# A change to a kernel

A Trainium2 kernel in raw Bass. Each change is traced through the code before it is run; then its result is given, and at the end why.

## The inputs

From the reference program:

~~~python
D_MODEL = 1024
BATCH = 1
SEQ = 256
DEPTH = 2
DEC_BATCH = 8
DEC_SEQ = 8
PAST_LEN = 2048
PAGE_SIZE = 128
RET_HEADS = 8
RET_DK = D_MODEL // 2 // RET_HEADS
RET_DV = 2 * RET_DK
RET_CHUNK = 128
MOBA_HEADS = 8
MOBA_HD = D_MODEL // 2 // MOBA_HEADS
MOBA_BLOCK = 256
MOBA_TOPK = 3
MOBA_QCHUNK = 128
ROPE_THETA = 10000.0
D_INNER = 2 * D_MODEL
SSM_HEAD_DIM = 64
SSM_HEADS = D_INNER // SSM_HEAD_DIM
SSM_GROUPS = 8
D_STATE = 128
CONV_W = 4
CONV_DIM = D_INNER + 2 * SSM_GROUPS * D_STATE
SSD_CHUNK = 128
MOE_GROUPS = 4
MOE_EXPERTS_PER_GROUP = 4
N_EXPERTS = MOE_GROUPS * MOE_EXPERTS_PER_GROUP
MOE_TOPK = 2
EXPERT_FF = D_MODEL // 2
MOE_TOKEN_BLOCK = 1024
NORM_EPS = 1e-6
EVEN_IN = 2 * RET_HEADS * RET_DK + 2 * RET_HEADS * RET_DV + 3 * MOBA_HEADS * MOBA_HD
EVEN_OUT = RET_HEADS * RET_DV + MOBA_HEADS * MOBA_HD
ODD_IN = D_INNER + CONV_DIM + SSM_HEADS
F32 = jnp.float32
kernel_name = "hybrid_retention_moba_ssd_hmoe_step"
~~~

The reference program's inputs, by name, type and shape:

~~~text
x_prompt: float32 [1, 256, 1024]
x_sample: float32 [8, 8, 1024]
state_ret: float32 [1, 8, 8, 64, 128]
cache_k: float32 [1, 160, 128, 8, 64]
cache_v: float32 [1, 160, 128, 8, 64]
page_table: int32 [8, 16]
state_ssm: float32 [1, 8, 32, 64, 128]
state_conv: float32 [1, 8, 3, 4096]
norm_mix: float32 [2, 1024]
norm_ffn: float32 [2, 1024]
w_in_even: float32 [1, 1024, 4608]
w_out_even: float32 [1, 1536, 1024]
q_norm: float32 [1, 64]
k_norm: float32 [1, 64]
w_in_odd: float32 [1, 1024, 6176]
conv_w: float32 [1, 4, 4096]
conv_b: float32 [1, 4096]
dt_bias: float32 [1, 32]
a_log: float32 [1, 32]
d_skip: float32 [1, 32]
ssd_norm: float32 [1, 2048]
w_out_odd: float32 [1, 2048, 1024]
w_router_group: float32 [2, 1024, 4]
w_router_expert: float32 [2, 1024, 16]
w_expert_gate: float32 [2, 16, 1024, 512]
w_expert_up: float32 [2, 16, 1024, 512]
w_expert_down: float32 [2, 16, 512, 1024]
~~~

## The kernel

This version passes the check below. Parts that the changes do not touch are left out, as marked.

~~~python
from contextlib import ExitStack
import numpy as np
import concourse.bass as bass
from concourse import mybir
F32 = mybir.dt.float32
I32 = mybir.dt.int32
ALU = mybir.AluOpType
ACT = mybir.ActivationFunctionType
AX_X = mybir.AxisListType.X
P = 128
D_MODEL, SEQ, DEC_BATCH, DEC_SEQ, PAST_LEN, PAGE = 1024, 256, 8, 8, 2048, 128
KC = D_MODEL // P
# ... lines 13 to 29 left out
CAP = 96
ST = CAP // 32
# ... lines 32 to 35 left out
def shape_constants():
# ... lines 37 to 65 left out
    before = np.broadcast_to(np.arange(8)[None, :] < np.arange(8)[:, None], (P, 8, 8))
    out = dict(cos=cos, sin=sin, dmat=dmat, kdec=by_tile(kdec), qdec=qdec, stdec=stdec, bmask=bmask, maskp=maskp,
               masks=masks, before=before, causal=ok, earlier=np.triu(np.ones((P, P)), 1),
               number=(CAP * np.arange(N_EXPERTS) + 1)[None, :].repeat(P, 0), ident=np.eye(P), ones=np.ones((P, P)))
    return {k: np.ascontiguousarray(v).astype(f) for k, v in out.items()}
class Own:
    def __init__(self, eng, sem, start=0):
        self.eng, self.sem, self.base, self.n, self.others = eng, sem, start, 0, []
# ... lines 74 to 80 left out
        for sem, value in self.others:
# ... lines 82 to 91 left out
def build(nc, d):
    with ExitStack() as ctx:
# ... lines 94 to 96 left out
        def sem(name):
            if name not in sems:
                sems[name] = ctx.enter_context(nc.semaphore(name))
            return sems[name]
# ... lines 101 to 157 left out
        def load_slot(sp, s, src, cols=None):
            k = src.shape[0] // P
            dst = ring[:, s, 0:k * src.shape[1]].rearrange("p (k n) -> p k n", k=k)
            sp.dma_start(dst, src.rearrange("(k p) n -> p k n", p=P)).then_inc(sem(f"slot{s}_loaded"), 16)
        def slot_loaded(pe, s, use):
            pe.wait_ge(sem(f"slot{s}_loaded"), 16 * use)
        def even_weights(sp):
            for n, c in enumerate(EVEN_COLS):
                if n >= N_SLOTS:
                    sp.wait_ge(sem("proj_done"), 3 * (n - N_SLOTS + 1))
                load_slot(sp, n % N_SLOTS, d["w_in_even"][0][:, c:c + 512])
        def norm_act(act, own, k, ready):
            ready(act)
            own.step_to(act.activation(sq_all, hT[:, :, :].rearrange("p a b -> p (a b)"), ACT.Square), sem("norm_sq"), k + 1)
            act.wait_ge(sem("norm_sum"), k + 1)
            own.step_to(act.activation(rs_all, bank[0][:, 0:NT], ACT.Sqrt, bias=eps[:, :], scale=1.0 / D_MODEL),
                       sem("norm_root"), k + 1)
        def norm_pe(pe, k):
            pe.wait_ge(sem("norm_sq"), k + 1)
            for c in range(KC):
                mm = pe.matmul(bank[0][:, 0:NT], ones[:, :], sq_all[:, NT * c:NT * c + NT], start=(c == 0), stop=(c == KC - 1))
            mm.then_inc(sem("norm_sum"), 1)
        def norm_dve(dve, own, k, gain):
            own(dve.memset(xnT[:, :, NT:NTP], 0.0))
            dve.wait_ge(sem("norm_root"), k + 1)
            own(dve.reciprocal(rs_all, rs_all))
            own.settle()
            for c in range(KC):
                ins = dve.scalar_tensor_tensor(out=xnT[:, c, 0:NT], in0=hT[:, c, :], scalar=gain[:, c:c + 1],
                                               in1=rs_all, op0=ALU.mult, op1=ALU.mult)
                if c < KC - 1:
                    own(ins)
            own.step_to(ins, sem("xn_ready"), k + 1)
        def transpose_x_pe(pe):
            pe.wait_ge(sem("x_loaded"), 48)
            pe.wait_ge(sem("consts_loaded"), 16 * N_CONSTS)
            for c in range(KC):
                for t, n in ((0, P), (1, P), (2, NS)):
                    mm = pe.transpose(bank[c][:, P * t:P * t + n], x_tok[0:n, t, P * c:P * c + P], ident[0:n, 0:n])
                mm.then_inc(sem("x_turned"), 1)
        def transpose_x_dve(dve, own):
            for c in range(KC):
                dve.wait_ge(sem("x_turned"), c + 1)
                own.step_to(dve.tensor_copy(hT[:, c, :], bank[c][:, 0:NT]), sem("h_ready"), c + 1)
            own.settle()
        PROJ_BANKS = 4
        def even_proj_pe(pe):
            pe.wait_ge(sem("xn_ready"), 1)
            idx = 0
            for n in range(7):
                slot_loaded(pe, n % N_SLOTS, n // N_SLOTS + 1)
                for t in range(3):
                    if idx >= PROJ_BANKS:
                        pe.wait_ge(sem("proj_taken"), idx - PROJ_BANKS + 1)
                    b = bank[1 + idx % PROJ_BANKS]
                    for k in range(KC):
                        mm = pe.matmul(b[:, :], xnT[:, k, P * t:P * t + P], slot_k[n % N_SLOTS][:, k, :],
                                       start=(k == 0), stop=(k == KC - 1))
                    mm.then_inc(sem("proj_done"), 1)
                    idx += 1
            for c in range(8):
                n = 7 + c // 4
                slot_loaded(pe, n % N_SLOTS, n // N_SLOTS + 1)
                pe.wait_ge(sem("proj_taken"), idx - PROJ_BANKS + 1)
                b = bank[1 + idx % PROJ_BANKS]
                for k in range(KC):
                    mm = pe.matmul(b[:, 0:NT], slot_k[n % N_SLOTS][:, k, P * (c % 4):P * (c % 4) + P], xnT[:, k, 0:NT],
                                   start=(k == 0), stop=(k == KC - 1))
                mm.then_inc(sem("proj_done"), 1)
                idx += 1
        def even_proj_act(act, own):
            dests = [(q_tok[x], 0) for x in ("rq", "rk", "mq", "mk", "mv", "rv")] + [(q_tok["rv"], 512)]
            roots = {2: 0, 3: 1}
            idx = 0
            for n, (dst, c0) in enumerate(dests):
                for t in range(3):
                    act.wait_ge(sem("proj_done"), idx + 1)
                    own.step_to(act.copy(dst[:, t, c0:c0 + 512], bank[1 + idx % PROJ_BANKS][:, :]), sem("proj_taken"), idx + 1)
                    idx += 1
            for i in range(2):
                act.wait_ge(sem("qk_sums"), i + 1)
                own.step_to(act.activation(small[:, 24 * i:24 * i + 24], small[:, 24 * i:24 * i + 24], ACT.Sqrt,
                                          bias=eps[:, :], scale=1.0 / HD), sem("qk_roots"), i + 1)
            act.wait_ge(sem("x_loaded"), 48 + 16 * 16)
            for c in range(8):
                act.wait_ge(sem("proj_done"), idx + 1)
                own.step_to(act.activation(catT[:, c, :], bank[1 + idx % PROJ_BANKS][:, 0:NT], ACT.Silu), sem("proj_taken"), idx + 1)
                idx += 1
        def heads(x):
            return x.rearrange("p t (h e) -> p t h e", h=HEADS)
        def even_rope_dve(dve, own):
            H2 = HD // 2
            over = lambda table: table.unsqueeze(2).to_broadcast([P, 3, HEADS, table.shape[2]])
            def rope(x, k):
                xh, a, b = heads(x), heads(rope_a), heads(rope_b)
                own.settle()
                own(dve.tensor_tensor(a, xh, over(cos[:, :, :]), ALU.mult))
                own(dve.tensor_tensor(b[:, :, :, 0:H2], xh[:, :, :, H2:HD], over(sin[:, :, 0:H2]), ALU.mult))
                own(dve.tensor_tensor(b[:, :, :, H2:HD], xh[:, :, :, 0:H2], over(sin[:, :, H2:HD]), ALU.mult))
                own.settle()
                own.step_to(dve.tensor_tensor(x, rope_a, rope_b, ALU.add), sem("roped"), k)
            def head_sums(x, i):
                own.settle()
                own(dve.tensor_tensor(rope_a, x, x, ALU.mult))
                own.settle()
                own.step_to(dve.tensor_reduce(small[:, 24 * i:24 * i + 24].rearrange("p (t h) -> p t h", t=3),
                                             heads(rope_a), AX_X, ALU.add), sem("qk_sums"), i + 1)
                own.settle()
            def qk_norm(x, i, gain):
                dve.wait_ge(sem("qk_roots"), i + 1)
                r = small[:, 24 * i:24 * i + 24]
                own(dve.reciprocal(r, r))
                own.settle()
                own(dve.tensor_tensor(heads(x), heads(x), r.rearrange("p (t h) -> p t h", t=3).unsqueeze(3)
                                      .to_broadcast([P, 3, HEADS, HD]), ALU.mult))
                own.settle()
                own(dve.tensor_tensor(heads(x), heads(x), gain[:, :].unsqueeze(1).unsqueeze(1)
                                      .to_broadcast([P, 3, HEADS, HD]), ALU.mult))
            dve.wait_ge(sem("proj_taken"), 3)
            rope(q_tok["rq"], 1)
            dve.wait_ge(sem("proj_taken"), 6)
            rope(q_tok["rk"], 2)
            dve.wait_ge(sem("proj_taken"), 9)
            head_sums(q_tok["mq"], 0)
            dve.wait_ge(sem("proj_taken"), 12)
            head_sums(q_tok["mk"], 1)
            qk_norm(q_tok["mq"], 0, qg)
            rope(q_tok["mq"], 3)
            qk_norm(q_tok["mk"], 1, kg)
            rope(q_tok["mk"], 4)
            own.step_to(dve.tensor_tensor(q_dec[0:NS, :].rearrange("p (h e) -> p h e", h=HEADS),
                                         heads(q_tok["rq"])[0:NS, 2, :, :],
                                         qdec[:, :].unsqueeze(2).to_broadcast([NS, HEADS, HD]), ALU.mult), sem("roped"), 5)
            own.settle()
        TURNS = [("rq", j) for j in range(4)] + [("rk", j) for j in range(4)] + [("mq", j) for j in range(4)] \
            + [("dec", 0)] + [("mk", j) for j in range(4)]
        TURN_OF = {"rq": (1, rqT), "rk": (2, rkT), "mq": (3, mqT), "mk": (4, mkT)}
        def even_turn_pe(pe):
            for r, (x, j) in enumerate(TURNS):
                if r >= 2:
                    pe.wait_ge(sem("turn_taken"), r - 1)
                b = bank[5 + r % 2]
                if x == "dec":
                    pe.wait_ge(sem("roped"), 5)
                    for jj in range(4):
                        mm = pe.transpose(b[:, NS * jj:NS * jj + NS], q_dec[0:NS, P * jj:P * jj + P], ident[0:NS, 0:NS])
                else:
                    pe.wait_ge(sem("roped"), 5)
                    for t, n in ((0, P), (1, P), (2, NS)):
                        mm = pe.transpose(b[:, P * t:P * t + n], q_tok[x][0:n, t, P * j:P * j + P], ident[0:n, 0:n])
                mm.then_inc(sem("turned"), 1)
        def even_turn_act(act, own):
            act.wait_ge(sem("proj_done"), 29)
            for r, (x, j) in enumerate(TURNS):
                act.wait_ge(sem("turned"), r + 1)
                b = bank[5 + r % 2]
                if x == "dec":
                    ins = act.copy(qdT, b[:, 0:4 * NS].rearrange("p (j t) -> p j t", j=4))
                else:
                    if x == "mk" and j == 0:
                        act.wait_ge(sem("turned"), 13)
                    ins = act.copy(TURN_OF[x][1][:, j, :], b[:, 0:NT])
                own.step_to(ins, sem("turn_taken"), r + 1)
        def rows(h):
            return slice(HD * (h % 2), HD * (h % 2) + HD)
        def retention_pe(pe):
            rv, rk = q_tok["rv"], q_tok["rk"]
# ... lines 325 to 580 left out
        before = part(2432, 8, 8, of=xn_flat)
# ... lines 582 to 901 left out
        x_in = part(5120, KC, CAP, of=arena), part(5888, KC, CAP, of=arena)
# ... lines 903 to 949 left out
        def gate_rows_act(act, l):
            act.wait_ge(sem("gate_turned"), l + 1)
            act.copy(gate_T[0:16, :], bank[0][0:16, 0:NT]).then_inc(sem("gates_moved"), 1)
            act.wait_ge(sem("gates_moved"), 33 * l + 1)
            act.dma_start(gate_dram[l], gate_T[0:16, :]).then_inc(sem("gates_moved"), 16)
            act.wait_ge(sem("gates_moved"), 33 * l + 17)
            act.dma_start(gates, gate_dram[l].rearrange("e n -> (e n)").rearrange("(a m) -> a m", a=1)
                          .to_broadcast([P, N_EXPERTS * NT]).rearrange("p (e n) -> p e n", e=N_EXPERTS))\
                .then_inc(sem("gates_moved"), 16)
# ... lines 959 to 1070 left out
        def experts_act(act, l):
            def turn(e, par, half, first=False, last=False):
                if not last:
                    for f in range(FC):
                        act.wait_ge(sem("gu_ready"), 4 * e + f + 1 + UP * l)
                        wait_pos(act, "hid_done", 4 * e + f - 1 + UP * l)
                        act.activation(sil[:, f % 2, :], bank[1 + f % 2][:, 0:NT], ACT.Silu).then_inc(sem("sil_done"), 1)
            over_experts(act, None, turn, 0)
# ... lines 1079 to 1102 left out
        def few_pe(pe, l):
            E = N_EXPERTS * l
            def turn_x(e, par):
                pe.wait_ge(sem(f"x{par}_rows"), 128 * l + 16 * (e // 2 + 1))
                for half in range(2):
# ... lines 1108 to 1111 left out
                    for c in range(4):
                        mm = pe.transpose(bank[half][:, CAP * c:CAP * c + CAP], x_rows[0:CAP, par, P * (4 * half + c):P * (4 * half + c) + P],
                                          ident[0:CAP, 0:CAP])
# ... lines 1115 to 1165 left out
        def few_act(act, l):
            E = N_EXPERTS * l
            def load_x(e):
# ... lines 1169 to 1171 left out
                act.dma_start(x_rows[0:CAP, par, :], x_dram[CAP * e:CAP * e + CAP, :]).then_inc(sem(f"x{par}_rows"), 16)
            def take_x(e):
                act.wait_ge(sem("xs_turned"), 2 * (E + e) + 1)
                act.copy(x_in[e % 2][:, 0:4, :], bank[0][:, 0:4 * CAP].rearrange("p (k n) -> p k n", k=4)).then_inc(sem("x_in_a"), 1)
# ... lines 1176 to 1178 left out
            def take_y(e, s):
                n = ST * (E + e) + s
                act.wait_ge(sem("down_done"), DN * l + 8 * e + (3, 6, 8)[s])
                if s < 2:
                    wait_pos(act, f"y{e % 2}_stored", 64 * (8 * l + e // 2))
                act.copy(y_rows[:, e % 2, s, :], bank[6][:, 0:256]).then_inc(sem("y_taken_a"), 1)
            def store_y(e):
                n = ST * (E + e + 1)
                act.wait_ge(sem("y_taken_a"), (n + 1) // 2)
                act.wait_ge(sem("y_taken_d"), n // 2)
                for c in range(4):
                    act.dma_start(y_dram[CAP * e:CAP * e + CAP, 256 * c:256 * c + 256].rearrange("(s r) n -> r s n", s=ST),
                                  y_rows[pair_rows(c), e % 2, :, :]).then_inc(sem(f"y{e % 2}_stored"), 16)
            act.wait_ge(sem("rows_moved"), 192 * l + 96)
            load_x(0)
            load_x(1)
            take_x(0)
            load_x(2)
            for e in range(N_EXPERTS):
                for s in range(ST):
                    silu(e, s)
                if e + 1 < N_EXPERTS:
                    take_x(e + 1)
                if e + 3 < N_EXPERTS:
                    load_x(e + 3)
                for s in range(ST):
                    if (ST * (E + e) + s) % 2 == 0:
                        take_y(e, s)
                store_y(e)
            act.sem_inc(sem("gates_moved"), 33)
            act.sem_inc(sem("sil_done"), UP - ST * N_EXPERTS)
        def few_dve(dve, own, l):
            E = N_EXPERTS * l
            hi, lo = r1[7:9]
            g_hi, g_lo = r1[0:2]
            def step(ins):
                own(ins)
                own.settle()
            def take_x(e):
                dve.wait_ge(sem("xs_turned"), 2 * (E + e) + 2)
                dve.tensor_copy(x_in[e % 2][:, 4:8, :], bank[1][:, 0:4 * CAP].rearrange("p (k n) -> p k n", k=4)).then_inc(sem("gu_done"), 1)
            def hidden(e, s):
                dve.wait_ge(sem("sil_done"), UP * l + ST * e + s + 1)
                dve.tensor_tensor(hid_s[:, s, :], sil_s[:, s, :], bank[2 + s][:, P:2 * P], ALU.mult).then_inc(sem("hid_done"), 1)
            def take_hidden(e):
                dve.wait_ge(sem("hid_turned"), HT * l + e + 1)
                dve.tensor_copy(hid_t, bank[5][:, 0:ST * P].rearrange("p (s n) -> p s n", s=ST)).then_inc(sem("hid_t_set"), 1)
            def take_y(e, s):
                dve.wait_ge(sem("down_done"), DN * l + 8 * e + (3, 6, 8)[s])
                if s < 2:
                    wait_pos(dve, f"y{e % 2}_stored", 64 * (8 * l + e // 2))
                dve.tensor_copy(y_rows[:, e % 2, s, :], bank[7][:, 0:256]).then_inc(sem("y_taken_d"), 1)
            for at, g in ((hi, g_hi), (lo, g_lo)):
                step(dve.tensor_tensor(r16, place, at.to_broadcast([P, 3, 16]), ALU.is_equal))
                step(dve.tensor_tensor(r16, r16, gate_tok, ALU.mult))
                step(dve.tensor_reduce(g, r16, AX_X, ALU.add))
            take_x(0)
            for e in range(N_EXPERTS):
                for s in range(ST):
                    hidden(e, s)
                if e + 1 < N_EXPERTS:
                    take_x(e + 1)
                take_hidden(e)
                for s in range(ST):
                    if (ST * (E + e) + s) % 2 == 1:
                        take_y(e, s)
            dve.sem_inc(sem("acc_done"), DN - KC)
            dve.wait_ge(sem("rows_moved"), 192 * l + 192)
            for t, n in TILES:
                step(dve.tensor_scalar(y_pick[0:n, 0, t, :], y_pick[0:n, 0, t, :], g_hi[0:n, t, :], None, ALU.mult))
                own.step_to(dve.scalar_tensor_tensor(out=y_pick[0:n, 0, t, :], in0=y_pick[0:n, 1, t, :], scalar=g_lo[0:n, t, :],
                                                     in1=y_pick[0:n, 0, t, :], op0=ALU.mult, op1=ALU.add), sem("gu_done"), UP * l + N_EXPERTS + t + 1)
            for c in range(KC):
                dve.wait_ge(sem("hid_turned"), HT * l + N_EXPERTS + c + 1)
                dve.tensor_tensor(hT[:, c, :], hT[:, c, :], bank[c % 4][:, 0:NT], ALU.add).then_inc(sem("acc_done"), 1)
            dve.wait_ge(sem("acc_done"), DN * l + DN)
            own.settle()
            dve.sem_inc(sem("gu_done"), UP - N_EXPERTS - 3)
            dve.sem_inc(sem("hid_done"), UP - ST * N_EXPERTS)
        def moe_pool(pool, l):
            pool.wait_ge(sem("route_step"), 5 * l + 5)
            pool.wait_ge(sem("moved_taken"), MOVES * (l + 1))
            if l == 0:
                pool.wait_ge(sem("x_loaded"), 48 + 16 * 16)
            for c in range(2):
                for t, n in TILES:
                    pool.indirect_dma_start(x_dram, bass.IndirectOffsetOnAxis(slot_i[0:n, c, t:t + 1], 0), xn_tok[0:n, t, :], None)\
                        .then_inc(sem("rows_moved"), 16)
            for par in range(2):
                pool.wait_ge(sem(f"y{par}_stored"), 512 * (l + 1))
            for c in range(2):
                for t, n in TILES:
                    pool.indirect_dma_start(y_pick[0:n, c, t, :], None, y_dram, bass.IndirectOffsetOnAxis(slot_i[0:n, c, t:t + 1], 0))\
                        .then_inc(sem("rows_moved"), 16)
        def moe_pe(pe, l):
# ... lines 1274 to 1280 stand in the diff
                experts_pe(pe, l)
                pe.sem_inc(sem("xs_turned"), 2 * N_EXPERTS)
                pe.sem_inc(sem("hid_turned"), HT)
        def moe_act(act, own, l):
# ... lines 1285 to 1291 stand in the diff
                gate_rows_act(act, l)
                experts_act(act, l)
                for par in range(2):
                    act.sem_inc(sem(f"x{par}_rows"), 128)
                    act.sem_inc(sem(f"y{par}_stored"), 512)
                act.sem_inc(sem("x_in_a"), N_EXPERTS)
                act.sem_inc(sem("y_taken_a"), ST * N_EXPERTS // 2)
# ... lines 1299 to 1305 stand in the diff
            with dve.Else():
                experts_dve(dve, l)
                dve.sem_inc(sem("dve_steps"), few_steps)
                dve.wait_ge(sem("rows_moved"), 192 * l + 192)
                dve.sem_inc(sem("hid_t_set"), N_EXPERTS)
                dve.sem_inc(sem("y_taken_d"), ST * N_EXPERTS // 2)
        def expert_piece(sp, l, e, par, q):
            w = d[["w_expert_gate", "w_expert_up", "w_expert_down"][q]][l][bass.ds(e, 1)].rearrange("a k n -> (a k) n")
            load_slot(sp, 3 * par + q, w)
        def experts_sp(sp, l):
            with sp.Fori(1, N_EXPERTS // 2) as i:
                for par in range(2):
                    e = 2 * i + par
                    sp.wait_ge(sem("gu_ready"), 4 * e - 4 + UP * l)
                    expert_piece(sp, l, e, par, 0)
                    expert_piece(sp, l, e, par, 1)
                    sp.wait_ge(sem("down_done"), 8 * e - 8 + DN * l)
                    expert_piece(sp, l, e, par, 2)
        y_tok = part(0, 3, D_MODEL)
        def finish_pe(pe, ready):
            ready(pe)
            for t, n in ((0, P), (1, P), (2, NS)):
                for half in range(2):
                    b = bank[2 * t + half]
                    for c in range(4):
                        mm = pe.transpose(b[0:n, P * c:P * c + P], hT[:, 4 * half + c, P * t:P * t + n], ident[:, :])
                    mm.then_inc(sem("y_turned"), 1)
        def finish_act(act, own):
            for t, n in ((0, P), (1, P), (2, NS)):
                for half in range(2):
                    act.wait_ge(sem("y_turned"), 2 * t + half + 1)
                    own(act.copy(y_tok[0:n, t, 512 * half:512 * half + 512], bank[2 * t + half][0:n, :]))
                own.settle()
                dst = d["y_prompt"][0][P * t:P * t + P, :] if t < 2 else d["y_sample"].rearrange("b t n -> (b t) n")
                act.dma_start(dst, y_tok[0:n, t, :]).then_inc(sem("y_stored"), 16)
            act.wait_ge(sem("y_stored"), 48)
        half1, half3 = ring[:, 1, SLOT // 2:], ring[:, 3, SLOT // 2:]
        slots45 = ring[:, 4:6, :].rearrange("p a b -> p (a b)")
        RAW = 3 + SEQ + DEC_BATCH * (3 + DEC_SEQ)
        raw = part(0, 4, RAW)
        conv = part(1400, 2, NT)
        xc = part(2040, 2, 4, NT)
        xdt, xtl = part(4600, 3, 256), part(5368, 3, 256)
        b_tok = part(6136, 3, D_STATE)
        cb = part(7544, TRI)
        cs_rows = part(7992, 2, 4, NT)
        wts = part(10552, 4, TRI)
        y_sb, y_sq, y_rs = part(12344, 2, NT), part(12984, 2, NT), part(13624, NT)
        tails = part(14000, 32, 27)
        p_st = part(14864, 2, 256)
        cin_tok = part(9800, 4096)
        dt_v, dt_e, dt_w, dt_l, dt_m, dt, cs, tail, dtl = (part(10552 + 330 * i, NT) for i in range(9))
        b_diag = part(0, 8, D_STATE, of=half1)
        cin = half1[:, 1024:1792].rearrange("p (c r) -> p c r", c=32)
        stT = half3[:, 0:2048].rearrange("p (c b n) -> p c b n", c=2, b=8)
        causal = part(15504, TRI)
        y_cat = part(0, 16, NT, of=slots45)
        stb = [[part(5120, 8, D_STATE, of=slots45), part(6144, 8, D_STATE, of=slots45)],
               [part(7168, 8, D_STATE, of=slots45), part(0, 8, D_STATE, of=cat_flat)]]
        z_s = part(1024, 2, 2, NT, of=cat_flat)
        e_rows = part(2304, 16, NS, of=cat_flat)
        e_last = part(3328, 16, 8, of=cat_flat)
        tok3 = part(3456, 3, 96, of=cat_flat)
        y_in = part(3744, NS, of=cat_flat)
        w_dt = small[:, :].rearrange("p (k n) -> p k n", k=KC)
        cos_flat, sin_flat = (x[:, :, :].rearrange("p a b -> p (a b)") for x in (cos, sin))
        cw = part(0, 32, CONV_W, of=cos_flat)
        cbias = part(128, 32, of=cos_flat)
        skip, gain = part(0, 16, of=sin_flat), part(16, 16, of=sin_flat)
        dtb, alog, aexp = (sin_flat[0:32, 32 + i:33 + i] for i in range(3))
        H = slice(0, SSM_HEADS)
        def odd_setup_pool(pool):
            pool.wait_ge(sem("sm_ready"), 1)
            for dst, src in ((w_dt, d["w_in_odd"][0][:, 6144:6176].rearrange("(k p) n -> p k n", p=P)), (cw, d["conv_w"]),
                             (cbias, d["conv_b"]), (gain, d["ssd_norm"]), (dtb, d["dt_bias"]), (alog, d["a_log"])):
                pool.dma_start(dst, src).then_inc(sem("odd_consts"), 16)
            for g in range(2):
                pool.dma_start(skip[HD * g:HD * g + HD], d["d_skip"][g:g + 1].to_broadcast([HD, 16])).then_inc(sem("odd_consts"), 16)
            pool.wait_ge(sem("acc_done"), DN)
            pool.dma_start(cin_tok[0:24], d["state_conv"][0].rearrange("b r c -> (b r) c")).then_inc(sem("cin_loaded"), 16)
            pool.wait_ge(sem("xn_ready"), 3)
            pool.dma_start(causal, d["c_causal"]).then_inc(sem("odd_consts"), 16)
        ODD_CONSTS = 16 * 8
        def odd_weights(sp, g, par):
            for s, cols in ((2 * par, ((0, 256, 256), (2048, 256, 256))), (2 * par + 1, ((4096, 128, 128), (5120, 128, 128)))):
                width = cols[0][2] * 2
                dst = ring[:, s, 0:KC * width].rearrange("p (k n) -> p k n", k=KC)
# ... lines 1393 to 1794 left out
                dve.wait_ge(sem("yi_done"), s + 1)
                b, y = bank[6 + c], y_sb[:, c, :]
                own(dve.tensor_tensor(y_in, b[:, NT:NT + NS], e_rows[:, bass.ds(2 * s + c, 1), :].rearrange("p a n -> p (a n)"), ALU.mult))
                own.step_to(dve.scalar_tensor_tensor(out=y, in0=xc[:, par, c, :], scalar=skip[:, bass.ds(2 * s + c, 1)],
                                                    in1=b[:, 0:NT], op0=ALU.mult, op1=ALU.add), sem("y_taken"), 2 * s + c + 1)
                own.settle()
                own(dve.tensor_tensor(y[:, SEQ:NT], y[:, SEQ:NT], y_in, ALU.add))
                own.settle()
                own.step_to(dve.tensor_tensor(y, y, z_s[:, par, c, :], ALU.mult), sem("yz_set"), 2 * s + c + 1)
                own.settle()
            def normalise(s):
                dve.wait_ge(sem("y_root"), s + 1)
                own(dve.reciprocal(y_rs, y_rs))
                own.settle()
                for c in range(2):
                    ins = dve.scalar_tensor_tensor(out=y_cat[:, bass.ds(2 * s + c, 1), :].rearrange("p a n -> p (a n)"),
                                                   in0=y_sb[:, c, :], scalar=gain[:, bass.ds(2 * s + c, 1)], in1=y_rs,
                                                   op0=ALU.mult, op1=ALU.mult)
                    if c == 0:
                        own(ins)
                ins.then_inc(sem("y_normed"), 1)
            def turn(g, par, first=False, last=False):
                s, sp_ = g - 1, 1 - par
                if not first:
                    segments(s, sp_)
                    for t, n in ((0, P), (1, P), (2, NS)):
                        x_to_tok(s, t, n)
                    weights(s)
                    update(s, sp_, 0)
                if not last:
                    convolve(g, 0)
                    convolve(g, 1)
                if not first:
                    y_out(s, sp_, 0)
                    y_out(s, sp_, 1)
                    update(s, sp_, 1)
                if not last:
                    convolve(g, 2)
                    convolve(g, 3)
                if not first:
                    normalise(s)
            over_samples(dve, own, turn, 2 * 67)
        tails_tok = part(0, 4096)
        def odd_out_pe(pe):
            pe.wait_ge(sem("y_normed"), GROUPS)
            pe.wait_ge(sem("conv_done"), 4 * GROUPS)
            for i in range(8):
                if i >= 4:
                    pe.wait_ge(sem("tails_taken"), i - 3)
                for c in range(4):
                    mm = pe.transpose(bank[4 + i % 4][0:27, P * c:P * c + P], tails[:, 4 * i + c, :], ident[:, :])
                mm.then_inc(sem("tails_turned"), 1)
            for s in range(4):
                slot_loaded(pe, s, 18 if s == 3 else 19)
            for c in range(KC):
                if c >= 4:
                    pe.wait_ge(sem("h_ready"), 2 * KC + c - 3)
                for k in range(16):
                    mm = pe.matmul(bank[c % 4][:, 0:NT], slot_f[k // 4][:, k % 4, P * c:P * c + P], y_cat[:, k, :],
                                   start=(k == 0), stop=(k == 15))
                mm.then_inc(sem("odd_out"), 1)
        def odd_out_act(act, own):
            for i in range(8):
                act.wait_ge(sem("tails_turned"), i + 1)
                own.step_to(act.copy(tails_tok[0:27, 512 * i:512 * i + 512], bank[4 + i % 4][0:27, :]), sem("tails_taken"), i + 1)
            own.settle()
            act.dma_start(d["conv_prompt"][0, 0], tails_tok[0:3]).then_inc(sem("tails_stored"), 16)
            act.dma_start(d["conv_sample"][0].rearrange("b r c -> (b r) c"), tails_tok[3:27]).then_inc(sem("tails_stored"), 16)
        def odd_out_dve(dve, own):
            for c in range(KC):
                dve.wait_ge(sem("odd_out"), c + 1)
                own.step_to(dve.tensor_tensor(hT[:, c, :], hT[:, c, :], bank[c % 4][:, 0:NT], ALU.add), sem("h_ready"), 2 * KC + c + 1)
            own.settle()
        @block.sync
        def _(sp):
            sp.dma_start(x_tok[:, 0:2, :], d["x_prompt"][0].rearrange("(t p) n -> p t n", p=P)).then_inc(sem("x_loaded"), 32)
            sp.dma_start(x_tok[0:NS, 2, :], d["x_sample"].rearrange("b t n -> (b t) n")).then_inc(sem("x_loaded"), 16)
            sp.wait_ge(sem("consts_loaded"), 16 * N_CONSTS)
            even_weights(sp)
            sp.wait_ge(sem("eps_set"), 2)
            sp.wait_ge(sem("x_loaded"), 48)
            for n in range(14):
                sp.dma_start(x_dram[P * n:P * n + P, :], cat_flat[:, 0:D_MODEL]).then_inc(sem("x_loaded"), 16)
            for n in range(12, 14):
                sp.dma_start(y_dram[P * n:P * n + P, :], cat_flat[:, 0:D_MODEL]).then_inc(sem("x_loaded"), 16)
            keys_sp(sp)
            sp.wait_ge(sem("s_done"), 32)
            expert_piece(sp, 0, 0, 0, 1)
            sp.wait_ge(sem("kt_turned"), 128)
            expert_piece(sp, 0, 1, 1, 0)
            expert_piece(sp, 0, 1, 1, 1)
            sp.wait_ge(sem("p_turned"), 40)
            expert_piece(sp, 0, 0, 0, 2)
            sp.wait_ge(sem("v_used"), 32)
            expert_piece(sp, 0, 0, 0, 0)
            expert_piece(sp, 0, 1, 1, 2)
            experts_sp(sp, 0)
            odd_sp(sp)
            odd_out_sp(sp)
            sp.wait_ge(sem("odd_out"), KC)
            for e in range(2):
                for q in range(3):
                    expert_piece(sp, 1, e, e, q)
            experts_sp(sp, 1)
            for s in ("s00", "s01", "s10", "s11", "ps0", "ps1"):
                sp.wait_ge(sem(s + "_stored"), 64)
            sp.wait_ge(sem("tails_stored"), 32)
        @block.tensor
        def _(pe):
            transpose_x_pe(pe)
            norm_pe(pe, 0)
            even_proj_pe(pe)
            even_turn_pe(pe)
            retention_pe(pe)
            prompt_attn_pe(pe)
            sample_attn_pe(pe)
            even_out_pe(pe)
            norm_pe(pe, 1)
            moe_pe(pe, 0)
            norm_pe(pe, 2)
            odd_setup_pe(pe)
            odd_turn_pe(pe)
            odd_groups_pe(pe)
            odd_out_pe(pe)
            norm_pe(pe, 3)
            moe_pe(pe, 1)
            finish_pe(pe, lambda e: e.wait_ge(sem("acc_done"), 2 * DN))
        @block.scalar
        def _(act):
            own = Own(act, sem("act_steps"))
            load_consts(act)
            act.wait_ge(sem("eps_set"), 1)
            norm_act(act, own, 0, lambda e: e.wait_ge(sem("h_ready"), KC))
            even_proj_act(act, own)
            even_turn_act(act, own)
            retention_act(act, own)
            prompt_attn_act(act, own)
            sample_attn_act(act, own)
            norm_act(act, own, 1, lambda e: e.wait_ge(sem("h_ready"), 2 * KC))
            moe_act(act, own, 0)
            norm_act(act, own, 2, lambda e: e.wait_ge(sem("acc_done"), 8 * N_EXPERTS))
            odd_setup_act(act, own)
            odd_groups_act(act, own)
            odd_out_act(act, own)
            norm_act(act, own, 3, lambda e: e.wait_ge(sem("h_ready"), 3 * KC))
            act.wait_ge(sem("tails_stored"), 32)
            moe_act(act, own, 1)
            finish_act(act, own)
        @block.vector
        def _(dve):
            own = Own(dve, sem("dve_steps"))
            dve.memset(eps[:, :], EPS).then_inc(sem("eps_set"), 1)
            dve.memset(cat_flat[:, 0:D_MODEL], 0.0).then_inc(sem("eps_set"), 1)
            transpose_x_dve(dve, own)
            dve.wait_ge(sem("consts_loaded"), 16 * N_CONSTS)
            norm_dve(dve, own, 0, g_mix[:, 0, :])
            even_rope_dve(dve, own)
            retention_dve(dve, own)
            prompt_attn_dve(dve, own)
            sample_setup_dve(dve, own)
            sample_attn_dve(dve, own)
            even_out_dve(dve, own)
            norm_dve(dve, own, 1, g_ffn[:, 0, :])
            moe_dve(dve, own, 0)
            norm_dve(dve, own, 2, g_mix[:, 1, :])
            odd_setup_dve(dve, own)
            odd_groups_dve(dve, own)
# ... lines 1962 to 2009 left out
~~~

## The check

Each version is built for the chip and then run in the instruction-level simulator with its race detector on. The run must end, and the outputs must be finite and agree with the reference within bounds. A version can fail by a data race, a semaphore race, a deadlock, NaN or inf, wrong values, a read of memory that it has not written, or a refusal by the build. The simulator fills memory that was never written with NaN and refuses most reads of bytes that still belong to an earlier tile.

## Change 1, to the kernel above

~~~diff
--- before.py
+++ after.py
@@ -1274,7 +1274,7 @@
             route_pe(pe, l)
             pe.wait_ge(sem("route_step"), 5 * l + 4)
             n = pe.value_load(route_i[0:1, 0:1], min_val=0, max_val=NT)
-            with pe.If(n <= CAP):
+            with pe.If(n <= 7):
                 few_pe(pe, l)
             with pe.Else():
                 gate_rows_pe(pe, l)
@@ -1285,7 +1285,7 @@
             route_act(act, own, l)
             act.wait_ge(sem("route_step"), 5 * l + 4)
             n = act.value_load(route_i[0:1, 0:1], min_val=0, max_val=NT)
-            with act.If(n <= CAP):
+            with act.If(n <= 7):
                 few_act(act, l)
             with act.Else():
                 act.wait_ge(sem("rows_moved"), 192 * l + 96)
@@ -1299,7 +1299,7 @@
         def moe_dve(dve, own, l):
             route_dve(dve, own, l)
             n = dve.value_load(route_i[0:1, 0:1], min_val=0, max_val=NT)
-            with dve.If(n <= CAP):
+            with dve.If(n <= 7):
                 before = own.n
                 few_dve(dve, own, l)
                 few_steps = own.n - before
~~~

### Trace

1. Hunk 1 (`moe_pe`): the If condition changes from `n <= CAP` to `n <= 7`. Hunk 2 (`moe_act`): the same. Hunk 3 (`moe_dve`): the same. No shape, bank or index changes; the edit selects which code runs between `few_*` and the Else blocks, and so touches the semaphores and buffers of both.

2. Which branch runs? `route_i[0:1, 0:1]` is loaded with `max_val=NT` and was compared with the per-expert capacity 96, so it reads as the largest expert load. NT is 256 + 64 = 320 tokens, `MOE_TOPK` is 2 and there are 16 experts: 640 assignments, mean 40. The maximum is therefore at least 40, so Else runs in both layers. All three engines read the same word against the same bound, so they do not split.

3. Do the Else counts match the few counts? `gates_moved`: 1 + 16 + 16 = 33 in `gate_rows_act`, and `sem_inc(..., 33)` in `few_act`. `x{par}_rows`: 8 loads × 16 = 128 against `sem_inc` 128. `y{par}_stored`: 8 experts × 4 DMAs × 16 = 512 against 512. `x_in_a`: 16 against 16. `y_taken_a` and `y_taken_d`: 48 / 2 = 24 each. `xs_turned`: 32 against `2 * N_EXPERTS`. `hid_turned`: 16 + 8 = 24, the last wait of `few_dve`, against HT, whose value is in lines left out. `hid_t_set`: 16. `dve_steps` gets `few_steps`, matching `own.n`. The printed counts balance.

4. Can the Else hang? The act Else first waits `rows_moved` 192·l + 96; `moe_pool` issues 2 × 3 scatters, 96, before any wait on `y*_stored`. After `experts_act` the scalar queue adds 512 to both `y*_stored`, the pool issues six gathers, and the dve wait at 192·l + 192 is met. Layer 0 ends at 192, layer 1 at 384. No cycle appears.

5. What does the pool do in this branch? It has no If. It always runs `pool.indirect_dma_start(y_pick[0:n, c, t, :], None, y_dram, ...slot_i...)`. Who has written `y_dram`? One writer is `store_y`, inside `few_act`: `y_dram[CAP * e:CAP * e + CAP, ...]`, rows 0 to 1535 over 16 experts. The other is the sync queue: `for n in range(12, 14)`, rows 1536 to 1791. With Else taken in layer 0, `store_y` never runs.

6. Do the gathers reach rows below 1536? `number` starts expert e at 96e, with +1; a load of about 40 for expert 0 gives rows near 0 to 40, and expert 15 starts near 1440. Most slots lie below 1536. The increment of 512 on `y*_stored` stands in for stores that did not occur. So the first gather reads DRAM never written, which holds NaN.

7. Is the result used? The printed dve Else runs `experts_dve` and waits for `rows_moved`; the printed `y_pick` reads stand in `few_dve`. The NaN may thus not reach `hT`, and the outputs could stay right if only consumed values count. Yet the setup zeroes exactly the `y_dram` rows that `store_y` leaves unwritten, while `x_dram` is zeroed over all 14 blocks. With loads within 96, no gather slot needs rows 1536 onward, so that zeroing fits a need, at larger loads, for the rows that the gathers read to be written. In Else 1536 of 1792 rows lack a writer.

8. Could the gather race with the expert loop? The scalar `sem_inc` follows the last Silu in issue order; the Trainium skill's PSUM page says sequencer instructions do not wait for engine work to complete. PE and DVE work for expert 15 may still run while `y_pick` is filled, and norm 2 on scalar waits only `acc_done`. Whether `y_pick` overlaps those buffers is decided in left-out lines, so nothing is concluded.

9. Weighing: counts balance and no hang shows. The fault certain on every schedule is the layer-0 gather of `y_dram` rows that no instruction wrote. It is met at the end of the first expert loop. The doubt is whether a copy of unwritten bytes into an unused tile is itself refused. The forecast is a read of unwritten memory, with a pass as the alternative.

Verdict before the run: it reads memory that it has not written, or goes out of bounds (chance of passing: 36 in 100).

### Result

The version produced NaN or inf.

~~~text
NonfiniteError: y_slots has 131072 nan elements, 100% of the runs that the gather moves
~~~

## Trying a fix

Steps 5 and 6 found this fault. The 131072 NaN elements of `y_slots`, 100% of the runs moved, equal one 128-row gather of 1024 columns from `y_dram`. The repair must fill all 1792 rows before `moe_pool`; setup already has zeros and ordered waits.

~~~diff
--- before.py
+++ after.py
@@ -1876,6 +1876,7 @@
             for n in range(14):
                 sp.dma_start(x_dram[P * n:P * n + P, :], cat_flat[:, 0:D_MODEL]).then_inc(sem("x_loaded"), 16)
-            for n in range(12, 14):
-                sp.dma_start(y_dram[P * n:P * n + P, :], cat_flat[:, 0:D_MODEL]).then_inc(sem("x_loaded"), 16)
+            for n in range(2):
+                sp.dma_start(y_dram[7 * P * n:7 * P * n + 7 * P, :].rearrange("(s p) n -> p s n", p=P),
+                             cat_flat[:, 0:D_MODEL].unsqueeze(1).to_broadcast([P, 7, D_MODEL])).then_inc(sem("x_loaded"), 16)
             keys_sp(sp)
             sp.wait_ge(sem("s_done"), 32)
~~~

Two DMAs of 896 rows each now zero all 1792 rows of `y_dram`. They still add 32 to `x_loaded`, so the total stays 48 + 16 * 16, and the waits of `even_proj_act` and `moe_pool` still cover them. The source repeats, the destination does not. The new risk is the broadcast view of `cat_flat` in a DMA. A hidden risk is step 8: `y_pick` may overlap a buffer that the last expert still uses. A pass is more likely. Chance of passing: 75 in 100.

The patched version failed with a data race.

~~~text
RaceCondition: Single-core race (core 0)
WRITE(arena) without proper synchronization with prior op WRITE(arena) that updates rows_moved to 176, but this WRITE only waited on rows_moved >= 96. The prior op is SDMA packets on SWDGE queue 0 (qPoolDynamic) engines 0,1,2,3,4,5,6,7,8,9,10,11,12,13,14,15 (#166 on engine 0).
Prior Instruction I-20453 :  PL DMACopy out=[dt.float32@arena_set+13496:[[17100, 128], [1, 1024]]] in=[dt.float32@y_slots_set:[[1024, 1792], [1, 1024]], dt.int32@slot_i_set+4:[[6, 128], [1, 1]], R[Pool_last_index_20451]] queue=qPoolDynamic mode=Copy oob_is_err=True cce_op=AluOpType.bypass single_packet=False ant_dge_precooked=False  update:S[rows_moved]+=16
[cut]
~~~

### A second try, on top of the first

The first fault is gone: no NaN is reported, and a race that it hid now shows. Gather I-20453 writes 1024 columns of `arena` from 13496 and brings `rows_moved` to 176, 96 + 5 * 16, so it is the fifth gather. A later write knew only of 96. The message is cut before it names that write; likely it is the `cin_tok` load, columns 9800 to 13895. In Else, `moe_act` releases `y*_stored` only after `experts_act`, while `acc_done` can reach DN before the vector wait for 192. In `few_dve` the 192 comes first. The gathers have to end before any expert or later write. Releasing them after `gate_turned`, then waiting for 192 before `gate_rows_act`, orders all writers that depend on the scalar engine's expert work, and so covers step 8.

~~~diff
--- before.py
+++ after.py
@@ -1290,9 +1290,12 @@
             with act.Else():
                 act.wait_ge(sem("rows_moved"), 192 * l + 96)
+                act.wait_ge(sem("gate_turned"), l + 1)
+                for par in range(2):
+                    act.sem_inc(sem(f"y{par}_stored"), 512)
+                act.wait_ge(sem("rows_moved"), 192 * l + 192)
                 gate_rows_act(act, l)
                 experts_act(act, l)
                 for par in range(2):
                     act.sem_inc(sem(f"x{par}_rows"), 128)
-                    act.sem_inc(sem(f"y{par}_stored"), 512)
                 act.sem_inc(sem("x_in_a"), N_EXPERTS)
                 act.sem_inc(sem("y_taken_a"), ST * N_EXPERTS // 2)
~~~

The gathers start after the 96 of the scatters and the turned gates, and finish before the first Silu, so `acc_done` DN follows all of them. Semaphore totals stay the same. In `moe_pool` the pool needs only `route_step`, `moved_taken`, `y*_stored` and, in layer 0, `x_loaded`, so no cycle appears. The remaining risk is a left-out buffer in columns 9400 to 15543 of `arena` that is still live before the expert loop, or an early vector write there. A pass is more likely. Chance of passing: 72 in 100.

The patched version passed the check.

The pass confirms that the rows of `y_dram` that the gathers read are written and that the gathers are ordered before the later `arena` writes; the patched version was not run on a chip. Naming `cin_tok` was a guess. Columns 9400 to 15543 follow from the reported offset, 13496 - 4 * 1024, if `y_pick` is one block of 2 × 3 × 1024 columns; its declaration is left out. The first try asked that all 1792 rows be filled, but the gather needs written bytes only in the rows that it reads. The second try asked that the gathers end before any expert or later write, but they need to end only before a write to the same bytes. The second patch cures the race and orders more than that: no gather can overlap the first Silu or the expert work that depends on it any longer. The zeroing gives the gathers written bytes and so only quiets the NaN report, if nothing in Else reads `y_pick`. In that case skipping the gathers in Else, with `rows_moved` still raised by their 96, should remove both faults (not run).

## Why change 1 failed

The deciding rule for the NaN comes from the check: memory never written holds NaN, and the gather itself reports it. Before the change `few_act` ran, and its stores filled the rows of `y_dram` ahead of the gather. The printed reads of `y_pick` stand in `few_dve`, so the zeros likely feed nothing in Else. A chip would likely gather leftover bytes without harm to the outputs (not run), though the body of `experts_dve` is left out.

The second fault has its own rule. A DMA's write is ordered before a later write to the same bytes once the later writer has waited, directly or through another engine, for the full count of that DMA; here the later writer had waited only for 96 of `rows_moved`. In Else the scalar engine released the gathers after issuing its last Silu, while `acc_done` could let other engines go on before the gathers had landed. In `few_dve` the vector engine waits for all gathers before the `hT` additions that complete `acc_done`, and so protected those writers.

The trace in hindsight. Steps 5 to 7 found the unconditional gather from 1536 unwritten rows. The result settles the doubt of steps 7 and 9: the gather itself is refused, whether or not `y_pick` is consumed. It also bears out step 6, since all rows of the reported gather were unwritten.

Step 3 left HT open on a left-out line. Step 8 left open whether a gather could clash with other work, and concluded nothing. The run after the first patch shows that it does race with a later write to `arena`. The printed part of the message does not say whether that write belongs to expert work, to norm 2 or to the odd layer's setup. Step 4 established only that the dve wait for the gathers is met; it did not ask what `acc_done` lets start before that wait. In the patched version the scalar engine waits for all gathers before `gate_rows_act`, and the version passes.

To carry over. When a changed threshold sends a run into another branch, list the code outside the branch that still reads or writes its buffers. Find who writes the bytes it reads there, and what orders its own writes before the next user: a `sem_inc` that stands in for a store balances the count but writes nothing, and it may release a DMA later than the following code expects.
